# A change to a kernel

A Trainium2 kernel in raw Bass. Each change is traced through the code before it is run; then its result is given, and at the end why.

## The inputs

From the reference program:

~~~python
D_MODEL = 1024
BATCH = 1
SEQ = 512
DEPTH = 1
DEC_BATCH = 8
DEC_SEQ = 1
PAST_LEN = 4096
PAGE_SIZE = 128
N_META = 16
MLA_HEADS = 8
Q_LORA = 384
KV_LORA = 256
NOPE_DIM = 64
ROPE_DIM = 32
V_DIM = 64
ROPE_THETA = 10000.0
Q_BLOCK = 128
RET_HEADS = 4
RET_DK = 128
RET_DV = 128
RET_CHUNK = 128
D_FF = 2816
CONV_W = 3
LN_EPS = 1e-5
RMS_EPS = 1e-6
ALPHA = (2 * DEPTH) ** 0.25
BETA = (8 * DEPTH) ** -0.25
IN_SIZES = (Q_LORA, KV_LORA, ROPE_DIM, RET_HEADS * RET_DK, RET_HEADS * RET_DK, RET_HEADS * RET_DV, RET_HEADS * RET_DV, D_MODEL, D_MODEL)
N_IN = Q_LORA + KV_LORA + ROPE_DIM + 2 * RET_HEADS * RET_DK + 2 * RET_HEADS * RET_DV + 2 * D_MODEL
kernel_name = 'mla_retention_convffn_hybrid_step'
~~~

The reference program's inputs, by name, type and shape:

~~~text
x_prompt: float32 [1, 512, 1024]
x_sample: float32 [8, 1, 1024]
cache_kv_latent: float32 [1, 320, 128, 256]
cache_k_rope: float32 [1, 320, 128, 32]
state_retention: float32 [1, 8, 4, 128, 128]
state_ffn_conv: float32 [1, 8, 2, 2816]
page_table: int32 [8, 32]
meta_tokens: float32 [16, 1024]
ln0_g: float32 [1024]
ln0_b: float32 [1024]
w_in: float32 [1, 1024, 4768]
q_norm_g: float32 [1, 384]
kv_norm_g: float32 [1, 256]
w_uq: float32 [1, 384, 8, 96]
w_uk: float32 [1, 256, 8, 64]
w_uv: float32 [1, 256, 8, 64]
ret_gn_g: float32 [1, 512]
w_attn_out: float32 [1, 512, 1024]
w_ret_out: float32 [1, 512, 1024]
w_o: float32 [1, 1024, 1024]
ln1_g: float32 [1, 1024]
ln1_b: float32 [1, 1024]
w_ffn_in: float32 [1, 1024, 5632]
conv_w: float32 [1, 3, 2816]
conv_b: float32 [1, 2816]
w_ffn_out: float32 [1, 2816, 1024]
ln2_g: float32 [1, 1024]
ln2_b: float32 [1, 1024]
~~~

## The kernel

This version passes the check below. Parts that the changes do not touch are left out, as marked.

~~~python
from contextlib import ExitStack, contextmanager
import numpy as np
import concourse.bass as bass
from concourse import mybir
ALU = mybir.AluOpType
ACT = mybir.ActivationFunctionType
F32 = mybir.dt.float32
F32R = mybir.dt.float32r
I32 = mybir.dt.int32
AX = mybir.AxisListType.X
P = 128
D = 1024
KT = D // P
SEQ, META, DEC = 512, 16, 8
COLS = DEC + META + SEQ
HALF = COLS // 2
T0 = DEC + META
# ... lines 18 to 22 left out
NT = 5
# ... lines 24 to 27 left out
DFF = 2816
FT = DFF // P
PAGE, NPAGES = 128, 32
PAST = PAGE * NPAGES
NCH = 8
# ... lines 33 to 39 left out
SLOT_W = 256
# ... lines 41 to 94 left out
class Count:
    def __init__(self, sem, step=1, start=0):
        self.sem, self.step, self.n, self.term, self.inside = sem, step, start, 0, False
    def add(self, k=1):
        assert not k or not Count.looping or self.inside, f"not declared in the loop: {self.sem}"
        self.n += k
    def after(self, k=1):
        self.add(k)
        assert self.n > 0, f"a wait against zero: {self.sem}"
        return self.term + self.n * self.step
    looping = False
# ... lines 106 to 111 left out
        Count.looping = True
        yield i
        Count.looping = False
# ... lines 115 to 119 left out
def build(nc, ins, outs):
    ctx = ExitStack()
    with ctx:
        consts = {k: nc.inline_tensor(v, name=k + "_const") for k, v in shape_constants().items()}
        sems = {}
        def sem(name):
            sems[name] = ctx.enter_context(nc.semaphore(name))
            return sems[name]
# ... lines 128 to 134 left out
        XH = fixed("x_hi", [P, KT, COLS], F32R)
        XL = fixed("x_lo", [P, KT, COLS], F32R)
        RAW = fixed("w_raw", [P, 2, 8, SLOT_W])
        WH = fixed("w_hi", [P, 2, 8, SLOT_W], F32R)
        WL = fixed("w_lo", [P, 2, 8, SLOT_W], F32R)
# ... lines 140 to 146 left out
        SQ = fixed("square_consts", [P, 5, P])
        SMALL = fixed("small_consts", [P, 94])
        VT = fixed("vectors_T", [P, 9])
        CV = fixed("conv_T", [P, 88])
# ... lines 151 to 156 left out
        MV = fixed("mean_var", [P, NT, 2])
        SDV = fixed("std", [P, NT])
        RSV = fixed("rstd", [P, NT])
# ... lines 160 to 177 left out
        IDENT, ONES, MEAN, CENTRE, CAUSAL = (SQ[:, j, :] for j in range(5))
        (XK,), e0 = plan(0, ("x_tok", [P, NT, D]))
        e0 = max(e0, 32768)
        (VR, CN, LN0), _ = plan(e0 + 21760, ("vec_rows", [P, 2, P]), ("conv_rows", [16, 2, 1408]), ("ln0_T", [P, 2 * KT]))
# ... lines 182 to 189 left out
        (KS, VS, QBL, SOUT), _ = plan(
            101152, ("k_stack", [P, P], F32R), ("v_stack", [P, P], F32R), ("q_diag", [P, DEC, 32]), ("state_rows", [P, P]))
# ... lines 192 to 195 left out
        (CTOK, _, KTB, _, KRT, KRO, UQ, UK), e2 = plan(
            32768, ("c_tok", [P, NT, KVL]), ("gap0", [P, 944]), ("k_heads", [P, 2, COLS]), ("gap1", [P, 1200]),
            ("k_rope_T", [P, COLS]), ("k_rope_tok", [P, NT, ROPE]), ("w_uq", [P, 3, 2, P]), ("w_uk", [P, 2, P]))
        (QT, _, VB, UKT, SG, _), e2 = plan(
            61920, ("q_heads", [P, 2, COLS]), ("gap2", [P, 1072]), ("v_pair", [P, NT, P]), ("w_uk_T", [P, 2, 2, P]),
            ("gate_out", [P, 2, 2, LCOLS]), ("gap3", [P, 4 * DEAD]))
        assert e2 == e1
        (EX, PTS), e3 = plan(e2, ("probs", [P, 2, 528]), ("probs_T", [P, 2, NT, P]))
        (PGC,), _ = plan(0, ("pages_c", [P, 2, NPAGES, KVL]))
        (_, CTX, QAB, UV), e3b = plan(e3, ("gap5", [P, 392]), ("c_tok0", [T0, KVL]), ("q_abs", [P, 2, DEC, HEADS]), ("w_uv", [P, 2, 512]))
# ... lines 206 to 211 left out
        (QRP,), _ = plan(102752, ("q_spread", [P, DEC, 9, HEADS]))
# ... lines 213 to 224 left out
        (BH, BL, _, GWR, GWA), e5 = plan(
            0, ("ret_hi", [P, 4, LCOLS], F32R), ("ret_lo", [P, 4, LCOLS], F32R), ("gap4", [P, 8 * DEAD]), ("gated_ret", [P, 2, 2, LCOLS]),
            ("gated", [P, 2, LCOLS]))
# ... lines 228 to 232 left out
        XS = at("x_sum_T", 84000, [P, KT, COLS])
# ... lines 234 to 240 left out
        (TH, TL, HX), _ = plan(e6, ("x_sums_hi", [P, 4, 4, LHALF], F32R), ("x_sums_lo", [P, 4, 4, LHALF], F32R),
                               ("w_sum_hi5", [P, 4, P], F32R))
# ... lines 243 to 246 left out
        PS = ctx.enter_context(nc.psum_tensor("PS", [P, 8, 512], F32))
        def pair(p, lo=0, hi=P):
# ... lines 249 to 255 left out
        def head_space(hh, lo, n, rows=P):
# ... lines 257 to 263 left out
        s_fd = [sem(f"psum_full_for_dve{p}") for p in range(4)]
        s_act, s_dve, s_pool = sem("act_own_order"), sem("dve_own_order"), sem("pool_own_order")
        s_win = [sem(f"weights_landed{j}") for j in range(2)]
        s_whi, s_wsplit, s_done = sem("weights_hi"), sem("weights_split"), sem("slot_done")
        s_x = [sem(f"x_landed{t}") for t in range(NT)]
        names = ("consts_landed consts2_landed vectors_T_ready stats_ready std_ready "
                 "x_normed ln_turned x_hi_ready x_split x_tok_stored swap_ready k_feat q_feat g_ready "
# ... lines 271 to 274 left out
                 "kr_landed idx_in gate_free0 gate_free1 idx_ready rope_pages0 rope_pages1 rope_turned "
                 "page_turned q_spread half_scored q_staged parts_back "
                 "o_parts lat_turned s_full s_bank_free mx_ready mx_turned dg_ready "
                 "mx_spread exp_s sum_spread rs_ready pv_chunk pv_full olat_ready "
                 "ab_hi ab_split gates_back0 gates_back1 gates_back2 gates_back3 m_added m_hi m_split y_back "
# ... lines 280 to 293 stand in the diff
        w_in = ins["w_in"][0].rearrange("(k p) n -> p k n", p=P)
        w_ffi = ins["w_ffn_in"][0].rearrange("(k p) n -> p k n", p=P)
        w_ffo = ins["w_ffn_out"][0].rearrange("(k p) n -> p k n", p=P)
        w_ao = ins["w_attn_out"][0].rearrange("(k p) n -> p k n", p=P)
        w_ro = ins["w_ret_out"][0].rearrange("(k p) n -> p k n", p=P)
        w_o = ins["w_o"][0].rearrange("(k p) n -> p k n", p=P)
        w_uq = ins["w_uq"][0].rearrange("(k p) h n -> p k h n", p=P)
        w_uk = ins["w_uk"][0].rearrange("(k p) h n -> p k (h n)", p=P)
        w_uv = ins["w_uv"][0].rearrange("(k p) h n -> p k (h n)", p=P)
# ... lines 303 to 343 left out
        QUARTERS = quarter_homes()
# ... lines 345 to 360 left out
        def _(sp):
# ... lines 362 to 365 left out
            def slot(par, parts, first=False):
                if not first:
                    sp.wait_ge(raw_free.sem, raw_free.after())
                for dst, src in parts:
                    sp.dma_start(dst, src).then_inc(s_win[par], 16)
            def cols_slot(n, w, c0, c1, nk=8, k0=0, first=False):
                at_, ks = place(n, nk)
                slot(buf(n), [(RAW[:, at_, ks, 0:P], w[:, k0:k0 + nk, bass.ds(c0, P)]),
                              (RAW[:, at_, ks, P:2 * P], w[:, k0:k0 + nk, bass.ds(c1, P)])], first)
            sp.dma_start(XK[0:DEC, 0, :], ins["x_sample"][:, 0, :]).then_inc(s_x[0], 16)
            sp.dma_start(XK[DEC:T0, 0, :], ins["meta_tokens"]).then_inc(s_x[0], 16)
            for t in range(1, 3):
                sp.dma_start(XK[:, t, :], ins["x_prompt"][0, P * (t - 1):P * t, :]).then_inc(s_x[t], 16)
            cols_slot(0, w_in, OFF_RK, OFF_RV, first=True)
            for t in range(3, NT):
                sp.dma_start(XK[:, t, :], ins["x_prompt"][0, P * (t - 1):P * t, :]).then_inc(s_x[t], 16)
            cols_slot(1, w_in, OFF_RQ, OFF_RG, first=True)
            c2 = S["consts2_landed"]
            sp.dma_start(RR[:], consts["ret_rope"].ap()).then_inc(c2, 16)
            sp.dma_start(HC[:], consts["ret_head"].ap()).then_inc(c2, 16)
# ... lines 386 to 391 stand in the diff
            st_dram = ins["state_retention"][0].rearrange("b h k v -> k b h v")
            sto_dram = outs[8][0].rearrange("b h k v -> k b h v")
            def state_load(h):
                sp.dma_start(ST[:], st_dram[:, :, bass.ds(h, 1), :].rearrange("k b h v -> k b (h v)")
                             ).then_inc(S["state_landed"], 16)
# ... lines 397 to 406 left out
            sp.wait_ge(S["x_feat_dve"], 3)
            sp.dma_start(xT_scr, XS[:]).then_inc(S["x_tok_stored"], 16)
# ... lines 409 to 419 left out
            sp.dma_start(RAW[:, par, :, P + 96:P + 112], w_in[:, :, OFF_KR + 16:OFF_KR + 32]).then_inc(S["kr_landed"], 16)
            sp.dma_start(RAW[:, par, :, P + 112:P + 128], w_in[:, :, OFF_KR:OFF_KR + 16]).then_inc(S["kr_landed"], 16)
            sp.wait_ge(S["x_tok_stored"], 16)
            sp.dma_start(MR[64:P, :], consts["mla_rope"].ap()).then_inc(S["idx_in"], 16)
# ... lines 424 to 426 left out
            def head_weights(p):
                hw = S["head_w_landed"]
                for hh in range(2):
                    src = w_uq[:, :, bass.ds(p * 2 + hh, 1), :].rearrange("p k h n -> p k (h n)")
                    sp.dma_start(UQ[:, :, hh, 0:QD_], src[:, :, 0:QD_]).then_inc(hw, 16)
                    sp.dma_start(UQ[:, :, hh, QD_:QD_ + 16], src[:, :, QD_ - 16:QD_]).then_inc(hw, 16)
                    sp.dma_start(UQ[:, :, hh, QD_ + 16:P], src[:, :, NOPE:NOPE + 16]).then_inc(hw, 16)
                sp.dma_start(UK[:], w_uk[:, :, bass.ds(p * P, P)]).then_inc(hw, 16)
            head_weights(0)
            def store(dst, src):
                sp.dma_start(dst, src).then_inc(S["out_stored"], 16)
# ... lines 438 to 478 left out
            for j, name in enumerate(("ln1_g", "ln1_b")):
                sp.dma_start(GB1[:, j, :], ins[name][0].partition_broadcast(P)).then_inc(S["gb_landed"], 16)
# ... lines 481 to 485 left out
            for part, nf in enumerate(FFN_TILES):
# ... lines 487 to 496 left out
                else:
                    for j, (jj, s) in enumerate(Y_SLOTS):
                        cols_slot(no + j, w_ffo, jj * 2 * P, jj * 2 * P + P, hk, f0 + hk * s)
                        if j == 3:
                            sp.wait_ge(S["y_first"], 1)
                            for g, name in enumerate(("ln2_g", "ln2_b")):
                                sp.dma_start(GB2[:, g, :], ins[name][0].partition_broadcast(P)
                                             ).then_inc(S["gb_landed"], 16)
                f0 += nf
            cst = Count(S["cst_ready"])
            sp.wait_ge(cst.sem, cst.after(3))
            for j in range(2):
                store(outs[5][0, 0, j].rearrange("(f p) -> f p", p=P), CST[j:2 * FT:2, 0, :])
# ... lines 510 to 516 stand in the diff
                sp.wait_ge(y_out.sem, y_out.after())
                store(outs[0][0, P * (t - 1):P * t, :], YK[:, t, :])
            sp.wait_ge(out_stored.sem, out_stored.after(2 + DEC + NT))
# ... lines 520 to 527 stand in the diff
                nc.gpsimd.indirect_dma_start(
                    out=page_pair(b, c).rearrange("p r c -> p (r c)"), out_offset=None,
                    in_=pair_rows, in_offset=bass.IndirectOffsetOnAxis(ap=IDX2[:, b, c // 2:c // 2 + 1], axis=0)
                ).then_inc(page_sem(b, c), 16)
            def rope_page(b):
                nc.gpsimd.indirect_dma_start(
                    out=PGR[:, b % 2, :, :].rearrange("p r c -> p (r c)"), out_offset=None, in_=rope_rows,
                    in_offset=bass.IndirectOffsetOnAxis(ap=IDX[:, b, NCH:NCH + 1], axis=0)
# ... lines 536 to 538 left out
            for c in range(0, NCH, 2):
# ... lines 540 to 546 left out
            for b in range(1, DEC):
                for c in range(0, NCH, 2):
                    if b >= 3:
                        pool.wait_ge(S["pv_chunk"], (b - 3) * NCH + c + 2)
                    pool.sem_inc(S["go_on"])
                    turned = (b - 1) * NCH + c
                    if turned > 0:
                        pool.wait_ge(S["page_turned"], turned)
# ... lines 555 to 560 left out
        def _(act):
            chain = Count(S["act_own_order"])
            landed = [Count(s_win[j], 16) for j in range(2)]
            reuse = Count(s_done)
            done = Count(s_done)
            fa = [Count(s_fa[p]) for p in range(4)]
            def hi(n, nk=8, first=False):
                par = buf(n)
                act.wait_ge(landed[par].sem, landed[par].after(2))
                if not first:
# ... lines 571 to 588 stand in the diff
                act.wait_ge(stats.sem, stats.after())
                nc.scalar.activation(SDV[0:r, t:t + 1], MV[0:r, t, 1:2], ACT.Sqrt, bias=EPS[0:r, 0:1]
                                     ).then_inc(S["std_ready"], 1)
            def feat(t0, t1):
                cols = slice(tile_cols(t0)[0], sum(tile_cols(t1)))
                for k in range(4):
                    last = nc.scalar.activation(XS[:, k, cols], PS[:, 4 + k // 2, 256 * (k % 2):256 * (k % 2) + 256],
                                                ACT.Identity, scale=LN0[:, k:k + 1], bias=LN0[:, KT + k:KT + k + 1])
                last.then_inc(S["x_feat"], 1)
            def feat_hi(k0, cols):
# ... lines 599 to 605 stand in the diff
            act.wait_ge(S["x_feat_dve"], 1)
            act.wait_ge(S["x_feat"], 1)
            feat_hi(0, COL_A)
            act.wait_ge(S["x_feat_dve"], 2)
            feat_hi(4, COL_A)
            hi(1, first=True)
            deviation_of(3, tile_cols)
            deviation_of(4, tile_cols)
            act.wait_ge(turned.sem, turned.after(2))
            feat(3, 4)
            act.wait_ge(S["x_feat"], 2)
            feat_hi(0, COL_B)
            act.wait_ge(S["x_feat_dve"], 3)
            feat_hi(4, COL_B)
            k_feat, q_feat, head_done = Count(S["k_feat"]), Count(S["q_feat"]), Count(S["head_done"])
            def swap(scale):
                for lo in (0, 64):
                    ins_ = nc.scalar.activation(two(SW[lo:lo + 64, :]), pair(0, 64 - lo, 128 - lo), ACT.Copy,
# ... lines 624 to 739 left out
            def hi_quarter(n, q):
                par, k = buf(n), slice(2 * q, 2 * q + 2)
                if q == 0:
                    act.wait_ge(landed[par].sem, landed[par].after(2))
                    act.wait_ge(reuse.sem, reuse.after())
                last = nc.scalar.activation(WH[:, par, k], RAW[:, par, k], ACT.Copy)
                if q == 3:
                    last.then_inc(s_whi, 1)
# ... lines 748 to 814 left out
            def ret_hi():
                act.wait_ge(S["pv_chunk"], (DEC - 2) * NCH + 5)
# ... lines 817 to 854 left out
            def row_hi(t):
                act.wait_ge(turned.sem, turned.after())
# ... lines 857 to 903 left out
            for part, nf in enumerate(FFN_TILES):
# ... lines 905 to 924 left out
                def x_sums_hi():
                    act.wait_ge(S["sums_ready"], 4)
                    for j in range(4):
                        last = nc.scalar.activation(TH[:, j], TF[:, j], ACT.Copy)
                    last.then_inc(S["sums_hi"], 1)
                def save(j, bank, products):
                    act.wait_ge(product.sem, product.after(products))
                    nc.scalar.activation(SV[:, j], PS[:, bank, 0:LHALF], ACT.Copy).then_inc(S["sum_saved"], 1)
                def next_quarters(n):
                    par = buf(n)
                    a11, a12, _, a22 = raw_quarters(par)
                    act.wait_ge(landed[par].sem, landed[par].after(2))
                    act.wait_ge(reuse.sem, reuse.after())
                    for j, src, sums in ((0, a11, 0), (1, None, 1), (3, a22, 0), (2, None, 2), (4, None, 0), (5, a12, 0),
# ... lines 939 to 941 left out
                        nc.scalar.activation(QUARTERS[part][j][0][:], QUARTERS[part][j][2][:] if src is None else src, ACT.Copy
                                             ).then_inc(S["sums_hi"], 1)
# ... lines 944 to 1005 left out
        def _(dve):
            chain = Count(S["dve_own_order"])
            whi = Count(s_whi)
# ... lines 1009 to 1011 left out
            def lo(n, nk=8):
                at_, ks = place(n, nk)
                dve.wait_ge(whi.sem, whi.after())
                V.tensor_tensor(WL[:, at_, ks], RAW[:, at_, ks], WH[:, at_, ks].bitcast(F32), ALU.subtract
                                ).then_inc(s_wsplit, 1)
            def lo_quarter(n, q):
                par, k = buf(n), slice(2 * q, 2 * q + 2)
                if q == 0:
                    dve.wait_ge(whi.sem, whi.after())
                last = V.tensor_tensor(WL[:, par, k], RAW[:, par, k], WH[:, par, k].bitcast(F32), ALU.subtract)
                if q == 3:
                    last.then_inc(s_wsplit, 1)
            std, x_hi = Count(S["std_ready"]), Count(S["x_hi_ready"])
# ... lines 1025 to 1027 left out
            def x_stats(t):
                r = tile_cols(t)[1]
                dve.wait_ge(s_x[t], 16 if t else 32)
                for j in range(2):
                    V.bn_stats(STAT[0:r, t, j, :], XK[0:r, t, 512 * j:512 * j + 512]).then_inc(chain.sem, 1)
                    chain.add()
                dve.wait_ge(chain.sem, chain.after(0))
                V.bn_aggr(MV[0:r, t, :], STAT[0:r, t, :, :].rearrange("p a b -> p (a b)")).then_inc(S["stats_ready"], 1)
                stats.add()
            def x_norm(t):
                r = tile_cols(t)[1]
                dve.wait_ge(std.sem, std.after())
                V.reciprocal(RSV[0:r, t:t + 1], SDV[0:r, t:t + 1]).then_inc(chain.sem, 1)
                dve.wait_ge(chain.sem, chain.after())
                V.tensor_scalar(XK[0:r, t, :], XK[0:r, t, :], MV[0:r, t, 0:1], RSV[0:r, t:t + 1], ALU.subtract, ALU.mult
                                ).then_inc(S["x_normed"], 1)
            def feat(ks, t0, t1):
# ... lines 1045 to 1090 stand in the diff
                V.scalar_tensor_tensor(two(dst), pair(0), scale, two(RR[:, 0, :]), ALU.mult, ALU.mult).then_inc(chain.sem, 1)
                dve.wait_ge(chain.sem, chain.after())
                V.tensor_tensor(dst, dst, TP[:], ALU.add).then_inc(s_out, 1)
            def head_const(h, c0, n):
                return HC[:, bass.ds(h, 1), c0:c0 + n].rearrange("p a c -> p (a c)")
            C_KD, C_KD0, C_G1, C_GP = (2 * P + T0 + j for j in range(4))
            def outputs_back(h):
                dve.wait_ge(fd[3].sem, fd[3].after())
                V.tensor_copy(OT[:, DEC:T0], PS[:, 7, DEC:T0])
                V.tensor_copy(OT[:, T0:], PS[:, 6, :])
                dve.wait_ge(fd[2].sem, fd[2].after())
                dve.wait_ge(state_landed.sem, state_landed.after())
                V.scalar_tensor_tensor(ST[:].rearrange("p (a b) v -> p a (b v)", a=2),
                                       ST[:].rearrange("p (a b) v -> p a (b v)", a=2), head_const(h, C_G1, 1),
                                       PS[:, 4:6, :], ALU.mult, ALU.add).then_inc(S["sn_ready"], 1)
# ... lines 1106 to 1108 left out
            def inverse_deviation():
                dve.wait_ge(sd_ready.sem, sd_ready.after())
                V.reciprocal(ORS[:], ORS[:]).then_inc(chain.sem, 1)
            def readout(h):
                dve.wait_ge(g_ready.sem, g_ready.after())
                dve.wait_ge(chain.sem, chain.after())
                V.tensor_tensor(OC[:], OC[:], ORS[:], ALU.mult).then_inc(chain.sem, 1)
# ... lines 1116 to 1120 left out
            def ret_head(h, prev):
# ... lines 1122 to 1152 left out
                V.tensor_tensor(VS[32:64, :], VTOK[32:64, 0, :], VS[32:64, :].bitcast(F32), ALU.subtract).then_inc(chain.sem, 1)
# ... lines 1154 to 1182 left out
            V.tensor_scalar(IDX[:, :, NCH], PTI[:], 4.0, SMALL[:, 24:25], ALU.mult, ALU.add).then_inc(S["idx_ready"], 1)
# ... lines 1184 to 1193 left out
            def rotated(p, j):
                dve.wait_ge(chain.sem, chain.after(0))
                V.tensor_tensor(two(TQ[R0, 0, :]), pair(p, 96, 128), two(MR[R1, :]), ALU.mult)
                V.tensor_tensor(two(TQ[R0, 1, :]), pair(p, 64, 96), two(MR[R0, :]), ALU.mult).then_inc(chain.sem, 1)
# ... lines 1198 to 1208 left out
            V.reciprocal(RIN[:], RIN[:]).then_inc(chain.sem, 1)
# ... lines 1210 to 1214 left out
            V.reciprocal(QSQ[:, 2, :], QSQ[:, 2, :]).then_inc(chain.sem, 1)
# ... lines 1216 to 1223 left out
            def tokens_back():
# ... lines 1225 to 1232 left out
                V.tensor_copy(KRO[0:T0, 0, :], PS[0:T0, 7, P:P + ROPE]).then_inc(S["tok_out_ready"], 1)
# ... lines 1234 to 1256 left out
            def normalise(s):
# ... lines 1258 to 1261 left out
                V.reciprocal(SMX[0:r, at_ + 7:at_ + 8], SMX[0:r, at_ + 4:at_ + 5]).then_inc(chain.sem, 1)
# ... lines 1263 to 1265 left out
            def attn_pair(p, final=False):
# ... lines 1267 to 1304 left out
                V.tensor_copy(at_p[:, T0:], PS[:, 2, :]).then_inc(S["attn_done"], 1)
# ... lines 1306 to 1334 left out
            def inv_sum(par):
                dve.wait_ge(sums.sem, sums.after())
                V.reciprocal(SSM[:, par, 32:40], PS[:, 7, P + 8:P + 16]).then_inc(S["rs_ready"], 1)
# ... lines 1338 to 1343 left out
            def sample_dve(b):
# ... lines 1345 to 1355 left out
                else:
                    dve.wait_ge(S["ab_hi"], 1)
                    V.tensor_tensor(BL[:], BT[:, :, DEAD:], BH[:].bitcast(F32), ALU.subtract).then_inc(S["ab_split"], 1)
# ... lines 1359 to 1454 left out
            def row_norm(t, banks=(1, 3), gb_=GB1, rows=0):
# ... lines 1456 to 1462 left out
                dve.wait_ge(std.sem, std.after())
                V.reciprocal(RSV[0:r, t:t + 1], SDV[0:r, t:t + 1]).then_inc(chain.sem, 1)
                dve.wait_ge(chain.sem, chain.after())
                dve.wait_ge(S["row_taken"], rows + t + 1)
                V.scalar_tensor_tensor(y, y, RSV[0:r, t:t + 1], gb_[0:r, 1, :], ALU.mult, ALU.add).then_inc(S["x_normed"], 1)
# ... lines 1468 to 1517 left out
            first, gelu, h_hi = Count(S["conv_first"]), Count(S["gelu_done"]), Count(S["h_hi"])
            product, saved = Count(S["sum_product"]), Count(S["sum_saved"])
            quarter_hi, w_sum = Count(S["sums_hi"], start=1), Count(S["sums_ready"], start=4)
            def conv(m, f):
                dve.wait_ge(first.sem, first.after())
                V.scalar_tensor_tensor(ACC[:, m, DEC:], AB[:, m, 1:1 + LMETA + SEQ],
                                       CV[:, bass.ds(f + FT, 1)], ACC[:, m, DEC:], ALU.mult, ALU.add).then_inc(chain.sem, 1)
                chain.add()
                V.scalar_tensor_tensor(
                    ACC[:, m, 0:DEC], PV[:, bass.ds(f, 1), 1:2 * DEC:2].rearrange("p a c -> p (a c)"),
                    CV[:, bass.ds(f + FT, 1)], ACC[:, m, 0:DEC], ALU.mult, ALU.add).then_inc(chain.sem, 1)
# ... lines 1529 to 1531 left out
                V.scalar_tensor_tensor(
                    ACC[:, m, 0:DEC].rearrange("p (k r) -> p k r", k=2), css(f), CV[:, bass.ds(f + 2 * FT, 1)],
                    ACC[:, m, 0:DEC].rearrange("p (k r) -> p k r", k=2), ALU.mult, ALU.add).then_inc(S["conv_acc"], 1)
            for part, nf in enumerate(FFN_TILES):
# ... lines 1536 to 1545 left out
                def ffn_in_pair(i, next_a, next_b, between=None):
# ... lines 1547 to 1551 left out
                    for m in range(2):
# ... lines 1553 to 1557 left out
                        V.tensor_tensor(two(GL[:, m]), two(GL[:, m]), live_pair(2 + m), ALU.mult).then_inc(S["h_ready"], 1)
# ... lines 1559 to 1562 left out
                def x_sums():
# ... lines 1564 to 1567 left out
                    V.tensor_tensor(TF[:, 0], b12, b11, ALU.subtract).then_inc(ready, 1)
                    V.tensor_tensor(TF[:, 2], b22, b12, ALU.subtract).then_inc(ready, 1)
                    dve.wait_ge(ready, 1)
                    V.tensor_tensor(TF[:, 1], b22, TF[:, 0], ALU.subtract).then_inc(ready, 1)
                    dve.wait_ge(ready, 3)
                    V.tensor_tensor(TF[:, 3], b21, TF[:, 1], ALU.subtract).then_inc(ready, 1)
                def x_sums_lo():
                    dve.wait_ge(S["sums_hi"], 1)
                    V.tensor_tensor(TL[:], TF[:], TH[:].bitcast(F32), ALU.subtract).then_inc(S["sums_split"], 1)
                def next_quarters(n):
                    a11, a12, a21, a22 = raw_quarters(buf(n))
                    q = QUARTERS[part]
                    def quarter_lo(j, src, his, done_sem):
# ... lines 1581 to 1584 left out
                    split, ready = S["sums_split"], S["sums_ready"]
                    quarter_lo(0, a11, 1, split)
                    V.tensor_tensor(q[1][2][:], a11, a21, ALU.subtract).then_inc(ready, 1)
                    V.tensor_tensor(q[4][2][:], a21, a22, ALU.add).then_inc(ready, 1)
                    dve.wait_ge(ready, w_sum.after(2))
                    V.tensor_tensor(q[2][2][:], q[4][2][:], a11, ALU.subtract).then_inc(ready, 1)
                    quarter_lo(1, None, 1, split)
                    dve.wait_ge(ready, w_sum.after())
                    V.tensor_tensor(q[6][2][:], a12, q[2][2][:], ALU.subtract).then_inc(ready, 1)
# ... lines 1594 to 1599 left out
                def ffn_in_sums(i, next_a, next_b, last=False):
# ... lines 1601 to 1620 left out
                    V.tensor_tensor(GL[:, 0, LHALF:], GL[:, 0, LHALF:], PS[:, BANK_A, 0:LHALF], ALU.mult).then_inc(S["h_ready"], 1)
# ... lines 1622 to 1661 left out
            def conv_rows():
                dve.wait_ge(fd[3].sem, fd[3].after())
                V.tensor_copy(CST[0:2 * FT, 0, :], PS[0:2 * FT, 6, 0:P]).then_inc(S["cst_ready"], 1)
                for k in range(2):
                    V.tensor_copy(CST[0:4 * FT, 1 + k, :], PS[0:4 * FT, 7, k * P:(k + 1) * P]).then_inc(S["cst_ready"], 1)
# ... lines 1667 to 1694 left out
            for t in range(3, NT):
# ... lines 1696 to 1698 left out
                V.bn_aggr(MV[:, t, :], STAT[:, t, :, :].rearrange("p a b -> p (a b)")).then_inc(S["stats_ready"], 1)
# ... lines 1700 to 1702 left out
        def _(pe):
            T = nc.tensor
            free = [Count(s_free[p]) for p in range(4)]
            split = Count(s_wsplit)
            def tile(par, m, nk, xh, xl, k0, p, done=None, start=True, stop=True, halves=(0, 1), ks=None, n=HALF, kw=0):
                for k in ks or range(nk):
                    for w, xs in ((WH, (xh, xl)), (WL, (xh,))):
                        for j, x in enumerate(xs):
                            for half in halves:
                                bank = 2 * p + half
                                last = T.matmul(PS[:, bank, 0:n], w[:, par, kw + k, m * P:(m + 1) * P],
                                                x[:, k0 + k, half * n:(half + 1) * n],
                                                start=start and k == 0 and w is WH and j == 0,
                                                stop=stop and k == nk - 1 and w is WL)
                if done is not None:
                    last.then_inc(done, 1)
            def small(p, lhs, rhs, done):
                for half in range(2):
                    for i, (a, b) in enumerate(zip(lhs, rhs)):
                        last = T.matmul(PS[:, 2 * p + half, 0:HALF], a, b[:, half * HALF:(half + 1) * HALF],
# ... lines 1723 to 1729 stand in the diff
                    last = T.transpose(out if t else PS[:, 2, T0 * k:T0 * (k + 1)], XK[0:r, t, k * P:(k + 1) * P],
                                       IDENT[0:r, 0:r])
                last.then_inc(S["ln_turned"], 1)
            pe.sem_inc(s_free[0], 1)
            pe.sem_inc(s_free[1], 1)
            pe.sem_inc(s_free[2], 1)
# ... lines 1736 to 1746 stand in the diff
                        T.matmul(PS[:, 0, 0:HALF], w[:, 0, k, 0:P], x[:, k, 0:HALF], start=k == 0 and w is WH and x is XH,
                                 stop=k == 7 and x is XL)
                pe.wait_ge(S["vectors_T_ready"], 1)
                for k0 in (0, 4):
                    ks = range(k0, k0 + 4)
                    pe.wait_ge(S["x_hi_ready"], 1 + k0 // 4)
                    terms(WH, XH, ks)
                    if k0 == 0:
                        pe.wait_ge(split.sem, split.after())
                    terms(WL, XH, ks)
                    pe.wait_ge(x_split.sem, x_split.after())
# ... lines 1758 to 1772 stand in the diff
                tile(0, 0, 8, XH, XL, 0, 0, s_fa[0], halves=(1,), ks=range(4, 8))
                pe.wait_ge(S["conv_taken"], 1)
                tile(0, 1, 8, XH, XL, 0, 1, s_done, halves=(1,))
            k_feat, q_feat, g_ready = Count(S["k_feat"]), Count(S["q_feat"]), Count(S["g_ready"])
            inner, sn, ot = Count(S["inner_ready"]), Count(S["sn_ready"]), Count(S["ot_ready"])
            sq, sd, tok = Count(S["sq_ready"]), Count(S["sd_ready"]), Count(S["tok_ready"])
            def outputs():
# ... lines 1780 to 1784 left out
                T.matmul(PS[:, 7, 0:T0], VTOK[0:T0, 0, :], IN0[0:T0, :], start=True, stop=True).then_inc(s_fd[3], 1)
# ... lines 1786 to 1788 left out
                last.then_inc(s_fd[2], 1)
            def sample_out():
                pe.wait_ge(sn.sem, sn.after())
                for b in range(DEC):
                    rows_ = slice(32 * (b % 4), 32 * (b % 4) + 32)
                    last = T.matmul(PS[rows_, 6, 0:P], QBL[:, b, :], ST[:, b, :], start=b < 4, stop=b >= 4,
                                    skip_group_check=True)
                last.then_inc(S["sample_rows"], 1)
            rows_back = Count(S["rows_back"])
            def sample_sum():
                pe.wait_ge(rows_back.sem, rows_back.after())
                T.matmul(PS[:, 7, 32:32 + DEC], SOUT[:], SMALL[:, 58:58 + DEC], start=True, stop=True).then_inc(s_fd[3], 1)
# ... lines 1801 to 1816 left out
            def ret_head(prev):
                if prev:
                    ready = split.after()
                    pe.wait_ge(s_whi, ready)
                    by_weights(lambda: pe.wait_ge(split.sem, ready))
# ... lines 1822 to 1831 left out
                pe.wait_ge(split.sem, split.after())
# ... lines 1833 to 1843 left out
                for t in range(1, NT):
                    c, _ = evac_cols(t)
                    T.transpose(PS[:, 4, P * (t - 1):P * t], RK[:, c], IDENT)
                    last = T.transpose(PS[:, 5, P * (t - 1):P * t], RV[:, c], IDENT)
                last.then_inc(s_fd[2], 1)
# ... lines 1849 to 1852 left out
                for j, x in enumerate((RK, RV)):
                    for g in range(3):
                        last = T.matmul(PS[32 * g:32 * g + 32, 6, P * j:P * (j + 1)], x[:, 0:32], IDENT, start=True, stop=True,
                                        skip_group_check=True)
                last.then_inc(s_fd[3], 1)
# ... lines 1858 to 1860 left out
                for t in range(1, NT):
                    c, _ = evac_cols(t)
                    T.matmul(PS[:, 4, P * (t - 1):P * t], RK[:, c], RQ[:, c], start=True, stop=True)
                    last = T.matmul(PS[:, 5, P * (t - 1):P * t], KDEC[:, t, :], VTOK[:, t, :], start=True, stop=True)
                last.then_inc(s_fd[2], 1)
                T.matmul(PS[0:T0, 6, 0:T0], RK[:, 0:T0], RQ[:, 0:T0], start=True, stop=True)
                T.matmul(PS[:, 6, P:2 * P], KDEC[0:T0, 0, :], VTOK[0:T0, 0, :], start=True, stop=True
                         ).then_inc(s_fd[3], 1)
# ... lines 1869 to 1873 left out
            pe.wait_ge(split.sem, split.after())
# ... lines 1875 to 1880 left out
            pe.wait_ge(split.sem, split.after())
# ... lines 1882 to 1891 left out
            pe.wait_ge(split.sem, split.after())
# ... lines 1893 to 1905 left out
            def gate(g, k_range=range(8), full=False):
                half = g % 2
                if 0 in k_range:
                    if g % 4 == 0:
                        pe.wait_ge(split.sem, split.after())
# ... lines 1911 to 1941 left out
            def weigh(t):
                r = tile_cols(t)[1]
                for k in range(t + 1):
                    w = P if k else META
                    for hh in range(2):
                        rows_ = slice(64 * hh, 64 * hh + 64)
                        out = PS[rows_, 2, P * (t - 1):P * t] if t else PS[rows_, 3, 0:T0]
                        last = T.matmul(out, VB[0:w, k, rows_], PTS[0:w, hh, k, 0:r], start=k == 0, stop=k == t,
                                        skip_group_check=True)
# ... lines 1951 to 1975 left out
            def turn_tokens():
                for t in range(1, NT):
                    c, _ = evac_cols(t)
# ... lines 1979 to 1981 left out
                last.then_inc(s_fd[2], 1)
                for j in range(2):
                    T.transpose(PS[0:T0, 6, j * P:(j + 1) * P], CNT[:, j, 0:T0], IDENT)
                for t in range(1, NT):
                    c, _ = evac_cols(t)
                    T.transpose(PS[:, 7, ROPE * (t - 1):ROPE * t], KRT[0:ROPE, c], IDENT[0:ROPE, 0:ROPE])
                T.transpose(PS[0:T0, 7, P:P + ROPE], KRT[0:ROPE, 0:T0], IDENT[0:ROPE, 0:ROPE]).then_inc(s_fd[3], 1)
            def attn_pair(p, first=False):
# ... lines 1990 to 2002 left out
                last.then_inc(s_fd[2], 1)
# ... lines 2004 to 2016 left out
                last.then_inc(s_fd[3], 1)
# ... lines 2018 to 2033 left out
                last.then_inc(s_fd[1], 1)
# ... lines 2035 to 2080 left out
            def score_new(b):
                out = PS[0:DEC, 6, 256:264]
                for ct in range(2):
                    T.matmul(out, CN8[:, ct, :], QAB[:, ct, b, :], start=ct == 0, stop=False,
                             skip_group_check=True)
# ... lines 2086 to 2294 left out
            for part, nf in enumerate(FFN_TILES):
# ... lines 2296 to 2303 left out
                def sum_product(j, xh, xl, bank, start, saves):
# ... lines 2305 to 2310 left out
                    hi_, lo_, _ = QUARTERS[part][j]
# ... lines 2312 to 2412 left out
def kernel(**inputs):
# ... lines 2414 to 2418 left out
    arrays, ins, outs = {}, {}, []
    for name in _INS:
        a = _np.ascontiguousarray(inputs[name])
        arrays[f"in_{name}_dram"] = a
        ins[name] = nc.dram_tensor(f"in_{name}_dram", a.shape, _mybir.dt.from_np(a.dtype), kind="ExternalInput").ap()
    for i, shape in enumerate(_OUTS):
        outs.append(nc.dram_tensor(f"out_{i}_dram", shape, _mybir.dt.float32, kind="ExternalOutput").ap())
# ... lines 2426 to 2428 left out
~~~

## The check

Each version is built for the chip and then run in the instruction-level simulator with its race detector on. The run must end, and the outputs must be finite and agree with the reference within bounds. A version can fail by a data race, a semaphore race, a deadlock, NaN or inf, wrong values, a read of memory that it has not written, or a refusal by the build. The simulator fills memory that was never written with NaN and refuses most reads of bytes that still belong to an earlier tile. The race detector takes semaphore waits and drains, with what follows from them, as order. Queue order serves between TensorE's matmuls and transposes, except in the row-tile case below; on another engine it does not order a compute instruction's write after an earlier compute instruction's read, whatever the distance. It also counts as data races, when nothing orders them, two engines on one PSUM bank and 32-partition quadrant, reads included; two matmuls from different row tiles of one tiling mode into one bank and quadrant; and two Pool instructions in which different Q7 cores both read or both write the same 16 partitions, the cores being counted from each operand's start partition. A wait on an engine's compute instruction covers its earlier compute instructions. Most reads of SBUF or PSUM bytes last written under another tensor's name are refused, padding included.

## Change 1, to the kernel above

~~~diff
--- before.py
+++ after.py
@@ -280,14 +280,15 @@
                  "ln0_ready x_feat x_feat_dve conv_turned conv_taken sample_rows rows_back merge_full merge_taken o_full o_taken row_full row_taken y_first y_full y_taken "
                  "gb_landed conv_first conv_acc gelu_done h_ready "
                  "h_hi cst_ready go_on rows_set "
-                 "sum_product sum_saved sums_ready sums_hi sums_split").split()
+                 "sum_product sum_saved sums_ready sums_hi sums_split "
+                 "unit_landed conv_w_landed conv_w_turned x0_scaled x0_normed").split()
         for n in names:
             sem(n)
-        s_pg = [[sem(f"pages_landed{j}_{c}") for c in range(2, NCH)] for j in range(2)]
-        s_pf = [[sem(f"first_pages_landed{j}_{c}") for c in range(2)] for j in range(3)]
+        s_pg = [[sem(f"pages_landed{j}_{c}") for c in range(2, NCH, 2)] for j in range(2)]
+        s_pf = [sem(f"first_pages_landed{j}") for j in range(3)]
         def page_sem(b, c):
             c -= c % 2
-            return s_pf[b % 3][c] if c < 2 else s_pg[b % 2][c - 2]
+            return s_pf[b % 3] if c < 2 else s_pg[b % 2][c // 2 - 1]
         def page_count(b, c):
             return b // 3 + 1 if c < 2 else b // 2 + 1
         S = sems
@@ -386,6 +387,7 @@
             sp.dma_start(SMALL[:], consts["small"].ap()).then_inc(c2, 16)
             sp.dma_start(CN[:].rearrange("p a b -> p (a b)"),
                          ins["state_ffn_conv"][0].rearrange("b j f -> (b j) f")).then_inc(c2, 16)
+            sp.dma_start(SQ[:, 1:5, :], consts["square"].ap()[:, 1:5, :]).then_inc(c2, 16)
             for q in range(4):
                 sp.dma_start(PTI[q:P:4, :], ins["page_table"].rearrange("b j -> j b"),
                              allow_slow_non_contiguous=True).then_inc(c2, 16)
@@ -510,7 +512,7 @@
             for b in range(DEC):
                 k, r = divmod(b, 4)
                 store(outs[9][0, b, 1].rearrange("(f p) -> f p", p=P), CST[r:4 * FT:4, 1 + k, :])
-            y_out = Count(S["x_normed"], start=2 * NT)
+            y_out = Count(S["x_normed"], start=2 * NT - 1)
             sp.wait_ge(y_out.sem, y_out.after())
             store(outs[1][:, 0, :], YK[0:DEC, 0, :])
             for t in range(1, NT):
@@ -520,8 +522,17 @@
             assert out_stored.n == 7 + 2 + DEC + NT
         @block.gpsimd
         def _(pool):
-            chain = Count(S["pool_own_order"])
-            turned = Count(S["ln_turned"])
+            for j in range(3):
+                pool.dma_start(VR[j * FT:(j + 1) * FT, 1, :],
+                               ins["conv_w"][0, j].rearrange("(k p) -> k p", p=P)).then_inc(S["conv_w_landed"], 16)
+            pool.dma_start(VR[3 * FT:4 * FT, 1, :],
+                           ins["conv_b"][0].rearrange("(k p) -> k p", p=P)).then_inc(S["conv_w_landed"], 16)
+            pool.wait_ge(S["x0_scaled"], 1)
+            nc.gpsimd.tensor_scalar(XK[0:T0, 0, :], XK[0:T0, 0, :], MV[0:T0, 0, 0:1], RSV[0:T0, 0:1], ALU.subtract, ALU.mult
+                                    ).then_inc(S["x0_normed"], 1)
+            for n in range(2):
+                pool.wait_ge(s_whi, n + 1)
+                nc.gpsimd.tensor_tensor(WL[:, n], RAW[:, n], WH[:, n].bitcast(F32), ALU.subtract).then_inc(s_wsplit, 1)
             pair_rows = ins["cache_kv_latent"][0].rearrange("n (q r) c -> (n q) (r c)", q=16)
             rope_rows = ins["cache_k_rope"][0].rearrange("n (q r) c -> (n q) (r c)", q=4)
             def chunk_pair(b, c):
@@ -571,18 +582,13 @@
                     act.wait_ge(reuse.sem, reuse.after())
                 at_, ks = place(n, nk)
                 nc.scalar.activation(WH[:, at_, ks], RAW[:, at_, ks], ACT.Copy).then_inc(s_whi, 1)
-            act.dma_start(SQ[:], consts["square"].ap()).then_inc(S["consts_landed"], 16)
+            act.dma_start(IDENT, consts["square"].ap()[:, 0, :]).then_inc(S["unit_landed"], 16)
             row = 0
             for name, k in (("q_norm_g", 3), ("kv_norm_g", 2), ("ret_gn_g", 4), ("ln0_g", 8), ("ln0_b", 8)):
                 rows_in = ins[name] if k == 8 else ins[name][0]
                 act.dma_start(VR[row:row + k, 0, :], rows_in.rearrange("(k p) -> k p", p=P)
                               ).then_inc(S["consts_landed"], 16)
                 row += k
-            for j in range(3):
-                act.dma_start(VR[j * FT:(j + 1) * FT, 1, :],
-                              ins["conv_w"][0, j].rearrange("(k p) -> k p", p=P)).then_inc(S["consts_landed"], 16)
-            act.dma_start(VR[3 * FT:4 * FT, 1, :],
-                          ins["conv_b"][0].rearrange("(k p) -> k p", p=P)).then_inc(S["consts_landed"], 16)
             stats, turned = Count(S["stats_ready"]), Count(S["ln_turned"])
             def deviation_of(t, tile=live_tile):
                 r = tile(t)[1]
@@ -599,7 +605,7 @@
                 nc.scalar.activation(XH[:, k0:k0 + 4, cols], XS[:, k0:k0 + 4, cols], ACT.Copy).then_inc(S["x_hi_ready"], 1)
             for t in range(3):
                 deviation_of(t, tile_cols)
-            hi(0, first=True)
+            landed[0].add(2)
             act.wait_ge(S["ln0_ready"], 1)
             act.wait_ge(turned.sem, turned.after(3))
             feat(1, 2)
@@ -1045,46 +1051,57 @@
                 cols = slice(tile_cols(t0)[0], sum(tile_cols(t1)))
                 dve.wait_ge(S["ln_turned"], t1 + 1)
                 for k in ks:
-                    src = PS[:, 4 + k // 2, 256 * (k % 2):256 * (k % 2) + 256] if t0 else PS[:, 2, T0 * k:T0 * (k + 1)]
+                    src = PS[:, 4 + k // 2, 256 * (k % 2):256 * (k % 2) + 256]
                     last = V.tensor_scalar(XS[:, k, cols], src, LN0[:, k:k + 1], LN0[:, KT + k:KT + k + 1], ALU.mult, ALU.add)
                 last.then_inc(S["x_feat_dve"], 1)
+            def feat_first():
+                x0 = XS[:, :, 0:T0]
+                dve.wait_ge(S["ln_turned"], 2)
+                V.tensor_tensor(x0, PS[:, 2, 0:KT * T0].rearrange("p (k c) -> p k c", k=KT),
+                                LN0[:, 0:KT].unsqueeze(2).to_broadcast([P, KT, T0]), ALU.mult).then_inc(chain.sem, 1)
+                dve.wait_ge(chain.sem, chain.after())
+                V.tensor_tensor(x0, x0, LN0[:, KT:2 * KT].unsqueeze(2).to_broadcast([P, KT, T0]), ALU.add
+                                ).then_inc(S["x_feat_dve"], 1)
             def feat_lo(k0, cols):
                 dve.wait_ge(x_hi.sem, x_hi.after())
                 V.tensor_tensor(XL[:, k0:k0 + 4, cols], XS[:, k0:k0 + 4, cols], XH[:, k0:k0 + 4, cols].bitcast(F32),
                                 ALU.subtract).then_inc(S["x_split"], 1)
             x_stats(0)
             x_stats(1)
-            x_norm(0)
+            dve.wait_ge(std.sem, std.after())
+            V.reciprocal(RSV[0:T0, 0:1], SDV[0:T0, 0:1]).then_inc(S["x0_scaled"], 1)
             x_norm(1)
             x_stats(2)
             dve.wait_ge(fd[0].sem, fd[0].after())
             V.tensor_copy(LN0[:], PS[:, 0, 9:9 + 2 * KT]).then_inc(S["ln0_ready"], 1)
+            V.tensor_copy(VT[:], PS[:, 0, 0:9]).then_inc(S["vectors_T_ready"], 1)
             x_norm(2)
-            V.tensor_copy(CV[:], PS[:, 1, 0:4 * FT])
-            V.tensor_copy(VT[:], PS[:, 0, 0:9]).then_inc(S["vectors_T_ready"], 1)
+            dve.wait_ge(s_win[0], 32)
+            V.tensor_copy(WH[:, 0], RAW[:, 0]).then_inc(s_whi, 1)
             dve.wait_ge(S["ln0_ready"], 1)
-            feat(range(KT), 0, 0)
+            feat_first()
             feat(range(4, KT), 1, 2)
-            lo(0)
             feat_lo(0, COL_A)
             feat_lo(4, COL_A)
             x_stats(3)
             x_stats(4)
             x_norm(3)
             x_norm(4)
+            dve.wait_ge(S["conv_w_turned"], 1)
+            V.tensor_copy(CV[:], PS[:, 1, 0:4 * FT]).then_inc(S["vectors_T_ready"], 1)
             feat(range(4, KT), 3, 4)
             feat_lo(0, COL_B)
             feat_lo(4, COL_B)
             vt = Count(S["vectors_T_ready"])
-            dve.wait_ge(vt.sem, vt.after())
+            dve.wait_ge(vt.sem, vt.after(2))
             dve.wait_ge(S["conv_turned"], 1)
             V.tensor_copy(PV[:].rearrange("p f c -> p (f c)"), PS[:, 3, 0:2 * DEC * FT]).then_inc(S["conv_taken"], 1)
-            lo(1)
+            whi.add(2)
             swap_ready, q_feat = Count(S["swap_ready"]), Count(S["q_feat"])
             state_landed, sd_ready, g_ready = Count(S["state_landed"], 16), Count(S["sd_ready"]), Count(S["g_ready"])
             final_stored = Count(S["final_state_stored"], 16)
             c2 = Count(S["consts2_landed"], 16)
-            dve.wait_ge(c2.sem, c2.after(8))
+            dve.wait_ge(c2.sem, c2.after(9))
             def rotate(dst, scale, s_out):
                 dve.wait_ge(swap_ready.sem, swap_ready.after())
                 V.tensor_tensor(TP[:], SW[:], RR[:, 1, :], ALU.mult)
@@ -1723,7 +1740,10 @@
                                         start=i == 0, stop=i == len(lhs) - 1)
                 last.then_inc(done, 1)
             def x_forward(t):
-                pe.wait_ge(normed.sem, normed.after())
+                if t:
+                    pe.wait_ge(normed.sem, normed.after())
+                else:
+                    pe.wait_ge(S["x0_normed"], 1)
                 r = tile_cols(t)[1]
                 for k in range(KT):
                     out = PS[:, 4 + k // 2, 256 * (k % 2) + P * ((t - 1) % 2):256 * (k % 2) + P * ((t - 1) % 2) + P]
@@ -1736,11 +1756,19 @@
             pe.sem_inc(s_free[3], 1)
             x_split, normed = Count(S["x_split"]), Count(S["x_normed"])
             c1, c2 = Count(S["consts_landed"], 16), Count(S["consts2_landed"], 16)
-            pe.wait_ge(c1.sem, c1.after(10))
-            T.transpose(PS[:, 0, 0:9 + 2 * KT], VR[0:9 + 2 * KT, 0, :], IDENT[0:9 + 2 * KT, 0:9 + 2 * KT])
-            T.transpose(PS[:, 1, 0:4 * FT], VR[0:4 * FT, 1, :], IDENT[0:4 * FT, 0:4 * FT]).then_inc(s_fd[0], 1)
-            for t in range(3):
+            def keep_warm(n):
+                for _ in range(n):
+                    T.matmul(PS[:, 3, 3 * P:4 * P], IDENT, IDENT, start=True, stop=True, skip_group_check=True)
+            pe.wait_ge(S["unit_landed"], 16)
+            keep_warm(8)
+            pe.wait_ge(c1.sem, c1.after(5))
+            T.transpose(PS[:, 0, 0:9 + 2 * KT], VR[0:9 + 2 * KT, 0, :], IDENT[0:9 + 2 * KT, 0:9 + 2 * KT]).then_inc(s_fd[0], 1)
+            keep_warm(4)
+            for t in (1, 0, 2):
                 x_forward(t)
+            pe.wait_ge(S["conv_w_landed"], 16 * 4)
+            T.transpose(PS[:, 1, 0:4 * FT], VR[0:4 * FT, 1, :], IDENT[0:4 * FT, 0:4 * FT]).then_inc(S["conv_w_turned"], 1)
+            keep_warm(8)
             def first_slot():
                 def terms(w, x, ks):
                     for k in ks:
@@ -1758,15 +1786,16 @@
                     terms(WH, XL, ks)
                 pe.wait_ge(S["x_feat"], 1)
                 pe.wait_ge(S["x_feat_dve"], 2)
+                tile(0, 1, 8, XH, XL, 0, 1, halves=(0,))
                 x_forward(3)
-                tile(0, 1, 8, XH, XL, 0, 1, halves=(0,), ks=range(4))
                 x_forward(4)
-                tile(0, 1, 8, XH, XL, 0, 1, halves=(0,), ks=range(4, 8))
-                pe.wait_ge(c2.sem, c2.after(8))
+                keep_warm(6)
+                pe.wait_ge(c2.sem, c2.after(9))
                 rows = CN[:].rearrange("p a b -> p (a b)")
                 for f in range(FT):
                     last = T.transpose(PS[:, 3, 16 * f:16 * f + 16], rows[:, f * P:(f + 1) * P], IDENT[0:16, 0:16])
                 last.then_inc(S["conv_turned"], 1)
+                pe.wait_ge(S["vectors_T_ready"], 2)
                 pe.wait_ge(x_split.sem, x_split.after())
                 tile(0, 0, 8, XH, XL, 0, 0, halves=(1,), ks=range(4))
                 pe.wait_ge(x_split.sem, x_split.after())
~~~

### Trace

1. The hunks, in order.
- Names: five new semaphores `unit_landed conv_w_landed conv_w_turned x0_scaled x0_normed`; `s_pg`, `s_pf` shrink; `page_sem` is re-indexed.
- SP: `SQ[:, 1:5, :]` loads on `consts2_landed`; `y_out` starts at `2 * NT - 1`.
- Pool: conv weight DMAs into `VR[:, 1, :]`; normalisation of `XK` tile 0; `WL[:, n]` for n = 0, 1 on `s_whi`, `s_wsplit`.
- ACT: only `IDENT` on `unit_landed`; conv DMAs leave; `hi(0)` becomes `landed[0].add(2)`.
- DVE: `feat_first` (bank 2, `LN0`); reciprocal for tile 0; `WH[:, 0]` copy; the `VT` copy (bank 0) moves up and the `CV` copy (bank 1) moves down; `lo(0)`, `lo(1)` go; `c2.after(9)`.
- PE: `keep_warm` into bank 3; order (1, 0, 2); bank 1 transpose later; `tile(0, 1, ..., halves=(0,))` (bank 2) moves up; new wait `vectors_T_ready >= 2`.

2. Page semaphores. `range(2, 8, 2)` gives three entries per j. `page_sem` maps c = 2, 4, 6 to indices 0, 1, 2, and c = 0 to `s_pf[b % 3]`. All in range. The count goes from 12 + 6 to 6 + 3, plus 5 new: four fewer.

3. `consts_landed`: five DMAs remain in the `VR[..., 0, :]` loop, 80 in all, and PE waits `c1.after(5)` = 80. `consts2_landed`: RR, HC, SMALL, CN, SQ and four PTI make 9, so 144 on DVE and PE. `conv_w_landed`: four DMAs, wait 64. Each wait is the full total, so no mix of partial increments meets it. Readers of ONES, MEAN, CENTRE, CAUSAL are in lines left out.

4. `x_normed`. DVE now increments it for tiles 1, 2, 3, 4 only. PE calls `normed.after()` for t = 1, 2, 3, 4: values 1, 2, 3, 4, matching. The first phase gives 4 instead of 5, hence `2 * NT - 1` = 9 on SP. Later uses of `x_normed` are in lines left out.

5. Tile 0 on Pool. DVE: `bn_aggr` into `MV[0:24, 0]`, ACT's Sqrt after `stats_ready` 1, DVE wait `std_ready` 1, reciprocal, `x0_scaled` 1. Pool waits on it, which covers MV, RSV and the `bn_stats` reads of XK. PE waits `x0_normed` 1 before transposing. All operands are SBUF and start at partition 0. Can the Pool instructions clash across Q7 cores? Every operand starts at partition 0, so core k serves partitions 16k..16k+15 in each instruction.

6. `s_whi`. Increment 1 is now DVE's copy, after `dve.wait_ge(s_win[0], 32)`, the two DMAs of slot 0. Increment 2 is ACT's `hi(1, first=True)`. Can ACT's land first and satisfy Pool's wait for 1? ACT runs `wait_ge(S["x_feat_dve"], 1)` before `hi(1)`. That increment comes from `feat_first`, which DVE issues after the WH copy, and a wait covers the engine's earlier instructions. So the order is 1 then 2. `whi.add(2)` leaves DVE's counter at 2 as before. Pool's `s_wsplit` increments are 1 and 2 in its loop order. The third needs the slot release through `raw_free`, whose definition is left out.

7. `ln_turned` in order (1, 0, 2, 3, 4). `feat_first` waits for 2, which is tile 0 into bank 2 columns 0..191 (8 × 24). `feat(…, 1, 2)` waits 3 and `feat(…, 3, 4)` waits 5. ACT waits 3 and 5. All agree with the new order. `feat_first` reads `LN0` after `wait_ge(S["ln0_ready"], 1)`; its second instruction waits on `chain`. It has one PSUM input. Increments of `x_feat_dve` stay at three.

8. Bank 0. PE transposes columns 0..24, then `s_fd[0]`. DVE reads LN0, then VT with `vectors_T_ready` 1. Does the first matmul into bank 0 come after? In `first_slot` the wait `vectors_T_ready >= 1` precedes the first `terms(WH, XH, ks)`, and it covers both reads.

9. `vectors_T_ready` 2 is the CV copy of bank 1. It follows `conv_w_turned` 1. PE's next write to bank 1 is `tile(0, 0, ..., p=0, halves=(1,))`, bank 2·0+1, behind the new wait for 2. Bank 1 is ordered both ways. Could value 1 be met by the wrong increment? Both come from DVE, and CV waits on a PE transpose issued after `x_forward(2)`, far behind the VT copy.

10. Bank 2. `tile(0, 1, ..., p=1, halves=(0,))` writes bank 2 after `x_feat_dve >= 2`, which covers `feat_first`'s read. Its inputs XH, XL for k = 0..7 and `WL` are covered by the `x_hi_ready`, `x_split` and `split` waits in the k0 loop. With `ks=None` it runs k = 0..7, start at k = 0, stop at k = 7: one group, the same sums.

11. Banks 4 to 7. `x_forward(3)` overwrites them after `x_feat` 1 and `x_feat_dve` 2, as the readers require. ACT reads banks 4, 5 (k = 0..3) and DVE banks 6, 7 (k = 4..7).

12. Bank 3 and `keep_warm`. Writes go to columns 384..511. The conv transposes fill 16f for f = 0..21, columns 0..351. The only printed reader in this phase is DVE's PV copy after `conv_turned` 1. All `keep_warm` calls precede that increment in PE's queue, and the Trainium skill, "TensorE: Matmul & The Clock Gate", states that matmuls start and end in program order. The row-tile exception: K = 128 matmuls against `IDENT[0:16, 0:16]` transposes use different tiling modes, both from partition 0. `IDENT` is read after `unit_landed` 16.

13. Deadlock? PE: `x_forward(1)` needs `normed` 1, from DVE `x_norm(1)`, needing ACT's Sqrt of tile 1; none waits on PE. `x_forward(0)` needs Pool, needing `x0_scaled`. DVE `x_norm(3)`, `x_norm(4)` come after `feat_lo(4, COL_A)` and need ACT's `deviation_of(3)`, `(4)`, behind `hi(1)`, which needs only slot 1's DMAs. PE's `split` 1 needs Pool n = 0, needing DVE's WH copy, which needs `fd[0]` and `std` 3. Pool n = 1 blocks the page gathers only until `hi(1)`. PE's wait `vectors_T_ready` 2 needs `conv_w_turned`, already issued. No cycle appears.

14. Legality of new operands. DVE `tensor_copy` writes F32R `WH` from F32 `RAW`; Pool `tensor_tensor` writes F32R `WL`, all in SBUF. Whether GpSimd may produce a float32r output, the Trainium skill does not say, so this stays open as a build risk. The Pool DMAs are F32 to F32 with contiguous 128-element rows. `WH + WL` still equals RAW up to rounding of the low part, since `WL` is formed from whatever `WH` holds.

15. Removed waits. `hi(0)` carried `landed[0]` 32, replaced on DVE; ACT's counter is kept by `add(2)`. ACT later overwrites `WH[:, 0]` after `reuse`, which follows PE's reads. `lo(0)`, `lo(1)` carried `whi` 1 and 2, now on Pool. DVE's later `lo(0)` rewrites `WL[:, 0]` after `whi` 3, which follows `reuse` on `s_done`, behind PE's `split` wait and so behind Pool's write.

16. Weighing. No printed line gives a certain fault. Possible ones, in order met: a build refusal of Pool's F32R output, then an unseen reader of `SQ[:, 1:5]` or counter on `x_normed`. The riskiest new access is DVE's late read `PS[:, 1, 0:4 * FT]` against PE's write to bank 1, closed by `pe.wait_ge(S["vectors_T_ready"], 2)`. The version is expected to pass.

Verdict before the run: it passes the check (chance of passing: 62 in 100).

### Result

The version passed the check. It also gave the right result on a Trainium2 chip.

## Why change 1 passed

A near version failed with a data race:

~~~text
PsumBankConflict: PSUM bank conflict (core 0): DVE READ(PS) and the earlier PE WRITE(PS) both use PSUM bank 3, partitions 0-31, and nothing orders them: the earlier instruction is PE instruction #136 and engine DVE is only synchronized with PE instructions through #132.
Prior Instruction I-4422 :  PE Matmult out=[dt.float32@PS_set+1920:[[4096, 128], [1, 128]]] in=[dt.float32@square_consts_59_set:[[640, 128], [1, 128]], dt.float32@square_consts_59_set:[[640, 128], [1, 128]]] start_tensor_calc=True stop_tensor_calc=True tile_size=(128, 128) tile_position=(0, 0) 
[cut]
~~~

From that version to this one:

~~~diff
--- before.py
+++ after.py
@@ -1790,4 +1790,5 @@
                 x_forward(3)
                 x_forward(4)
+                keep_warm(6)
                 pe.wait_ge(c2.sem, c2.after(9))
                 rows = CN[:].rearrange("p a b -> p (a b)")
@@ -1795,5 +1796,4 @@
                     last = T.transpose(PS[:, 3, 16 * f:16 * f + 16], rows[:, f * P:(f + 1) * P], IDENT[0:16, 0:16])
                 last.then_inc(S["conv_turned"], 1)
-                keep_warm(4)
                 pe.wait_ge(S["vectors_T_ready"], 2)
                 pe.wait_ge(x_split.sem, x_split.after())
~~~

The tightest place is PSUM bank 3, where the new `keep_warm` matmuls write `PS[:, 3, 3 * P:4 * P]` (columns 384..511) while DVE reads `PS[:, 3, 0:2 * DEC * FT]` (columns 0..351) into `PV`. Disjoint columns give no protection. The rule comes from the check and from the Trainium skill, "PSUM — Partial Sum Buffer": two engines on one bank and quadrant collide, whether or not they touch the same bytes.

DVE's read waits on `conv_turned`, incremented by `last.then_inc(S["conv_turned"], 1)`. A wait on that instruction covers PE's earlier ones, and every `keep_warm` call, the last being `keep_warm(6)`, stands before it.

The near version issued `keep_warm(4)` directly after that increment. Its message names a PE matmul at offset 1920 = 3 × 512 + 384, with `square_consts` as both operands, which is the `keep_warm` matmul. It is PE instruction #136, while DVE is synchronized only through #132: four instructions later, the last of the four. The DVE instruction is not printed; it is likely the `PV` copy. On a chip such an overlap would, by the skill page, raise `PSUM_COLLISION` and could corrupt the read (not run). The passing version also gave the right result on the chip.

The trace in hindsight. Step 12 decided it: it set the `keep_warm` columns 384..511 against the `PV` read of bank 3 and closed on all calls preceding the `conv_turned` increment, the very order that the near version broke. Step 16 ranked the bank 1 read by the `CV` copy as riskiest; the near version's run points at bank 3. Steps 3, 4, 6 and 15 rested partly on left-out lines (readers of `SQ[:, 1:5, :]`, later uses of `x_normed`, `raw_free`, the later `hi` and `lo` calls). The result settles those for the check, and settles step 14's doubt: the build accepted the F32R output on Pool, and the chip run was right.

To carry over. When filler matmuls are added into spare columns of a PSUM bank, check that each one is issued before the PE matmul, transpose or drain whose increment another engine's reader of that bank waits on, or after a wait on that reader; different columns in the same bank and quadrant still conflict.
